# A change to a kernel

A Trainium2 kernel in raw Bass. Each change is traced through the code before it is run; then its result is given, and at the end why.

## The inputs

From the reference program:

~~~python
D_MODEL = 1024
BATCH = 1
SEQ = 256
DEPTH = 2
CHUNK = 64
Q_BLOCK = 128
RMS_EPS = 1e-6
LRU_WIDTH = D_MODEL // 2
LRU_BLOCKS = 8
LRU_BLOCK_DIM = LRU_WIDTH // LRU_BLOCKS
CONV_WIDTH = 4
LRU_C = 8.0
MLSTM_WIDTH = D_MODEL // 2
MLSTM_HEADS = 4
MLSTM_HEAD_DIM = MLSTM_WIDTH // MLSTM_HEADS
AB_IN_COLS = 2 * LRU_WIDTH + 4 * MLSTM_WIDTH + 2 * MLSTM_HEADS
AB_OUT_WIDTH = LRU_WIDTH + MLSTM_WIDTH
DIFF_HEADS = 8
DIFF_V_DIM = D_MODEL // DIFF_HEADS
DIFF_QK_DIM = DIFF_V_DIM // 2
DIFF_WIDTH = DIFF_HEADS * DIFF_V_DIM
N_GROUPS = 4
EXPERTS_PER_GROUP = 8
N_EXPERTS = N_GROUPS * EXPERTS_PER_GROUP
TOP_K = 2
EXPERT_FF = D_MODEL // 2
N_AB_LAYERS = (DEPTH + 1) // 2
N_DIFF_LAYERS = DEPTH // 2
kernel_name = 'chunk_causal_hybrid_rglru_mlstm_diffattn_hmoe'
~~~

The reference program's inputs, by name, type and shape:

~~~text
x: float32 [1, 256, 1024]
norm_mix_g: float32 [2, 1024]
norm_ffn_g: float32 [2, 1024]
ab_w_in: float32 [1, 1024, 3080]
ab_w_out: float32 [1, 1024, 1024]
lru_conv_w: float32 [1, 4, 512]
lru_conv_b: float32 [1, 512]
lru_w_r: float32 [1, 8, 64, 64]
lru_b_r: float32 [1, 512]
lru_w_i: float32 [1, 8, 64, 64]
lru_b_i: float32 [1, 512]
lru_lambda: float32 [1, 512]
mlstm_b_i: float32 [1, 4]
mlstm_b_f: float32 [1, 4]
mlstm_norm_g: float32 [1, 4, 128]
diff_w_qkv: float32 [1, 1024, 3072]
diff_w_o: float32 [1, 1024, 1024]
diff_lambda_q1: float32 [1, 64]
diff_lambda_k1: float32 [1, 64]
diff_lambda_q2: float32 [1, 64]
diff_lambda_k2: float32 [1, 64]
diff_norm_g: float32 [1, 8, 128]
moe_w_group: float32 [2, 1024, 4]
moe_b_group: float32 [2, 4]
moe_w_expert: float32 [2, 1024, 32]
moe_b_expert: float32 [2, 32]
moe_w_up: float32 [2, 32, 1024, 1024]
moe_w_down: float32 [2, 32, 512, 1024]
final_norm_g: float32 [1024]
~~~

## The kernel

This version passes the check below. Parts that the changes do not touch are left out, as marked.

~~~python
import math
from contextlib import ExitStack
import concourse.bass as bass
from concourse import mybir
F32 = mybir.dt.float32
I32 = mybir.dt.int32
ALU = mybir.AluOpType
ACT = mybir.ActivationFunctionType
AX = mybir.AxisListType
P = 128
D = 1024
KT = D // P
S = 256
TT = S // P
EPS = 1e-6
HALF = 512
NH = D // HALF
# ... lines 18 to 21 left out
MH = 4
K_SCALE = float(P) ** -0.5
CHUNK = 64
DH = 8
DQK = 64
Q_SCALE = float(DQK) ** -0.5
LAMBDA_INIT = 0.8 - 0.6 * math.exp(-0.3 * 1)
LAYERS = 2
NG = 4
EPG = 8
NE = NG * EPG
# ... lines 33 to 37 left out
GH = KT // 2
SLOTS = 8
SLOT = 4096
MIX_STEPS = 8
MOE_STEPS = KT + FT
LAYER_STEPS = MIX_STEPS + NB * MOE_STEPS
# ... lines 44 to 73 stand in the diff
        def sb(name, shape, dt=F32):
            return ctx.enter_context(nc.sbuf_tensor(name, shape, dt))
        def sem(name):
            return ctx.enter_context(nc.semaphore(name))
# ... lines 78 to 84 left out
        before = sb("before", [P, P])
# ... lines 86 to 92 left out
        b_route = sb("b_route", [P, LAYERS, NG + NE])
        w_block = sb("w_block", [P, 2, WT, P])
        b_if = sb("b_if", [32 + MH, 1])
# ... lines 96 to 102 stand in the diff
                n *= d
            v = arena[:, at:at + n]
            if len(dims) == 1:
                return v
            names = "abcd"[:len(dims)]
            return v.rearrange(f"p ({' '.join(names)}) -> p {' '.join(names)}",
                               **{c: d for c, d in zip(names, dims)})
# ... lines 110 to 121 left out
        yT = xs[:, :, :].rearrange("p a (b s) -> p (a b) s", s=S)
        gr = [sb(f"gr{n}", [MH, S]) for n in range(2)] + [yT[0:MH, WT + n, :] for n in range(4)]
# ... lines 124 to 134 stand in the diff
        sgt = view(2560, TT, P)
# ... lines 136 to 159 left out
        enm = small[:, 36:44]
        den = small[:, 44:52]
        den2 = small[:, 52:60]
# ... lines 163 to 171 stand in the diff
        psum = [ctx.enter_context(nc.psum_tensor(f"bank{n}", [P, HALF], F32)) for n in range(8)]
        den_ps = psum[5]
        num_ps = psum[6:8]
        o_ps = psum[4:8]
# ... lines 176 to 193 left out
        fill_full = [sem(f"fill_full{n}") for n in range(FILL_BANKS)]
        fill_free = [sem(f"fill_free{n}") for n in range(FILL_BANKS)]
# ... lines 196 to 226 left out
        soft_max = sem("soft_max")
        soft_exp = sem("soft_exp")
        diff_ready = sem("diff_ready")
        pv_done = sem("pv_done")
        on_squares = sem("on_squares")
        early_out = sem("early_out")
# ... lines 233 to 263 left out
        N_PARAMS = 3
# ... lines 265 to 280 stand in the diff
            return slot(step).rearrange("p (k n) -> p k n", k=KT)
        def slot_e(step):
            return slot(step).rearrange("p (e n) -> p e n", e=EB)
        def wait_slot(eng, step):
            eng.wait_ge(slot_loaded[step % SLOTS], 16 * (step // SLOTS + 1))
        block = ctx.enter_context(nc.Block())
        @block.sync
        def _(sp):
# ... lines 289 to 292 left out
            def mixer(layer, w_in, w_out, order):
                base = layer * LAYER_STEPS
# ... lines 295 to 302 left out
            def experts(layer):
                base = layer * LAYER_STEPS + MIX_STEPS
                with sp.Fori(0, NB // 2) as i:
                    for par in range(2):
                        e0 = i * (2 * EB) + par * EB
                        for n in range(MOE_STEPS):
# ... lines 309 to 311 left out
                            sp.wait_ge(steps_done, i * (2 * MOE_STEPS) + (base + j - SLOTS + 1))
# ... lines 313 to 340 left out
        def _(pool):
            steps = [0]
            def link(ins):
                steps[0] += 1
                ins.then_inc(pool_step, 1)
                pool.wait_ge(pool_step, steps[0])
# ... lines 347 to 349 left out
            pool.affine_select(out=ident[:, :], in_=ident[:, :], compare_op=ALU.not_equal, fill=1.0, base=0,
                               pattern=[[-1, P]], channel_multiplier=1).then_inc(ident_ready, 1)
            link(pool.memset(ones[:, :], 1.0))
            pool.affine_select(out=before[:, :], in_=ones[:, :], compare_op=ALU.is_gt, fill=0.0, base=0,
                               pattern=[[1, P]], channel_multiplier=-1)
            pool.affine_select(out=upto[:, :], in_=ones[:, :], compare_op=ALU.is_ge, fill=0.0, base=0,
                               pattern=[[1, P]], channel_multiplier=-1)
# ... lines 357 to 368 left out
            inverse_root(rstd)
# ... lines 370 to 387 stand in the diff
            inverse_root(rstd)
            inverse_root(rstd)
        @block.tensor
        def _(pe):
# ... lines 392 to 398 left out
            def feature_major(n):
                pe.wait_ge(xs_ready, TT * (n + 1))
                for i in range(4):
                    wait_free(pe, f"norm{n}.{i}")
                    full(turn_tiles(bank_of(f"norm{n}.{i}"), xs, i), f"norm{n}.{i}")
            def stream_turned(layer, fills):
                for i in fills:
# ... lines 406 to 408 left out
                    full(turn_tiles(bank_of(name), h, i), name)
# ... lines 410 to 417 stand in the diff
                            ins = pe.matmul(bank_of(name)[:, at:at + NG + NE], xT[:, k, t * P:(t + 1) * P],
# ... lines 419 to 421 left out
            def mix_end(layer, finish):
                finish(2)
                stream_turned(layer, (0, 1))
                finish(3)
                wait_free(pe, f"router{layer}")
                if layer == 0:
                    pe.wait_ge(params_loaded, 16 * N_PARAMS)
                router(layer, (0, 1))
                stream_turned(layer, (2, 3))
# ... lines 431 to 437 stand in the diff
                for i, name in enumerate(names, first):
# ... lines 439 to 481 left out
            for g, src in enumerate((gr[4], gr[5])):
                for t in range(TT):
                    at = (g * TT + t) * MH
# ... lines 485 to 497 left out
            def head_values(hd):
# ... lines 499 to 505 left out
                pe.matmul(den_ps[:, MH + hd:MH + hd + 1], pb[:, P:2 * P], ones[:, 0:1], start=True, stop=False)
# ... lines 507 to 513 stand in the diff
            head_scores(1)
# ... lines 515 to 523 left out
            def mix(layer, turn, ks):
                n, t = turn // TT, turn % TT
                for k in ks:
                    ins = pe.matmul(bank_of(f"mix{layer}.{turn}")[:, :], yT[:, k, t * P:(t + 1) * P],
                                    slot_k(layer * LAYER_STEPS + 6 + n)[:, k, :], start=(k == 0), stop=(k == KT - 1))
                return ins
            pe.wait_ge(ya_ready, 1)
            for turn in range(4):
                wait_slot(pe, 6 + turn // TT)
                wait_free(pe, f"mix0.{turn}")
# ... lines 534 to 547 left out
            def gather(g, buf, part):
                for k in range(GH):
                    kt = part * GH + k
# ... lines 551 to 555 left out
            def packed(layer, i, par):
                base = layer * LAYER_STEPS + MIX_STEPS
# ... lines 558 to 588 left out
                for n in range(FT):
                    j = par * MOE_STEPS + KT + n
                    pe.wait_ge(slot_loaded[j % SLOTS], i * (16 * 3) + 16 * ((base + j) // SLOTS + 1))
# ... lines 592 to 604 left out
            def experts(layer):
# ... lines 606 to 611 left out
                bank = bank_of(name)
                pe.matmul(bank[:, 0:NE], before[:, :], both[:, 0, :], start=True, stop=True)
                pe.matmul(bank[:, NE:2 * NE], ones[:, :], both[:, 0, :], start=True, stop=False)
# ... lines 615 to 623 stand in the diff
                for part in range(2):
                    gather(g, 0, part)
# ... lines 626 to 628 left out
            def dense(layer):
                pe.wait_ge(flag_ready, layer + 1)
                over = pe.value_load(flag[0:1, layer:layer + 1], min_val=0, max_val=1)
                with pe.If(over != 0):
                    pe.wait_ge(dense_h[layer], 2)
                    for i in range(4):
                        turn_tiles(psum[i], xs, i).then_inc(dense_turned[layer], 1)
# ... lines 636 to 660 left out
            s1 = LAYER_STEPS
            project_T(s1, ["dq0", "dq1"])
            project_T(s1 + 1, ["dk0", "dk1"])
            project_N(s1 + 2, ["dv0", "dv1"])
# ... lines 665 to 696 stand in the diff
                    name = f"dy{2 * half + i}"
                    wait_free(pe, name)
                    for c in range(2):
                        for t in range(TT):
                            k = 2 * i + c
# ... lines 702 to 739 stand in the diff
        def _(act):
# ... lines 741 to 758 left out
            def norm_squares(n, pieces=range(TT * NH)):
                for piece in pieces:
                    t, half = (piece % TT, piece // TT) if n in (1, 3) else (piece // NH, piece % NH)
                    if n == 0:
                        act.wait_ge(x_loaded[t], 16)
                    else:
                        act.wait_ge(h_ready, 4 * (n - 1) + piece + 1)
                    if n in (0, 1, 3) and piece >= 2:
                        act.wait_ge(squares, 4 * n + piece - 1)
                    bank = psum[6 + piece % 2] if n in (0, 1, 3) else acc[piece]
                    act.activation(bank[:, :], h[:, t, half * HALF:(half + 1) * HALF], ACT.Square,
                                   accum_out=ss[:, t, half:half + 1]).then_inc(squares, 1)
                    if n in (1, 3) and t == TT - 1:
                        act.sem_inc(steps_done, 1)
            def second_rows(root):
                act.wait_ge(root_ready, root)
                act.activation(xs[:, 1, :], h[:, 1, :], ACT.Copy, scale=rstd[:, 1:2]).then_inc(xs_ready, 1)
            def turned(n, i, at):
                name = f"norm{n}.{i}"
                wait_full(act, name)
                for c in range(2):
                    k = 2 * i + c
                    ins = act.activation(xT[:, k, :], bank_of(name)[:, c * S:(c + 1) * S], ACT.Copy,
                                         scale=cols[:, at + k:at + k + 1])
# ... lines 783 to 786 left out
            def step_done():
                act.sem_inc(steps_done, 1)
# ... lines 789 to 796 left out
            act.activation(l1b, l1a, ACT.Exp, scale=-1.0).then_inc(lam_exp, 1)
            act.wait_ge(f_abs, 1)
            act.activation(gr[2], gr[2], ACT.Exp, scale=-1.0).then_inc(f_exp, 1)
# ... lines 800 to 808 left out
            for j in range(WT):
                name = f"lru{j}"
                wait_full(act, name)
                act.activation(r_g[:, j, :], bank_of(name)[:, 0:S], ACT.Sigmoid, bias=cols[:, R_BR + j:R_BR + j + 1])
                free(act.activation(i_g[:, j, :], bank_of(name)[:, S:2 * S], ACT.Sigmoid,
# ... lines 814 to 820 stand in the diff
            act.wait_ge(lru_floor, 1)
# ... lines 822 to 829 left out
            act.activation(enm, am[:, 8:16], ACT.Exp).then_inc(enm_ready, 1)
            def head_exp(hd):
                act.wait_ge(w_arg, hd + 1)
                act.activation(wbuf[:, hd % 2, :], wbuf[:, hd % 2, :], ACT.Exp, scale=-1.0).then_inc(w_exp, 1)
# ... lines 834 to 845 left out
            act.activation(gt, gt, ACT.Tanh, scale=math.sqrt(2.0 / math.pi)).then_inc(gelu_tanh, 1)
# ... lines 847 to 850 left out
            def packed(layer, i, par):
# ... lines 852 to 859 left out
                act.activation(y_s[:, 0:HALF], hy[0][:, :], ACT.Copy).then_inc(y_act, 1)
            def experts(layer):
                n, at = 1 + 2 * layer, R_FFN + layer * KT
# ... lines 863 to 868 left out
                act.activation(rs[:, 10:20], rs[:, 0:10], ACT.Exp).then_inc(route_exp, 1)
# ... lines 870 to 872 left out
            def dense(layer):
                act.wait_ge(flag_ready, layer + 1)
                over = act.value_load(flag[0:1, layer:layer + 1], min_val=0, max_val=1)
                with act.If(over != 0):
                    with act.Fori(0, NE) as e:
                        for f in range(FT):
                            act.wait_ge(dense_gu[layer], e * FT + (f + 1))
                            act.wait_ge(dense_h[layer], e * FT + (f + 2))
                            act.activation(ovs, psum[f % 2][:, 0:S], ACT.Sigmoid).then_inc(dense_sig[layer], 1)
# ... lines 882 to 888 left out
            act.activation(lsum, lsum, ACT.Exp).then_inc(lsum_exp, 1)
            def attend_copy(name):
                kind, i = name[:2], int(name[2:])
                if kind == "dv":
                    copy_fill(dv[:, i % TT, (i // TT) * HALF:(i // TT + 1) * HALF], name)
                else:
                    copy_fill(pair(dq if kind == "dq" else dk, i), name)
                if i % 2:
# ... lines 897 to 935 stand in the diff
            dense(1)
            norm_squares(4)
        @block.vector
        def _(dve):
            steps = [0]
            roots = [0]
            def link(ins):
                steps[0] += 1
                ins.then_inc(dve_step, 1)
                dve.wait_ge(dve_step, steps[0])
# ... lines 946 to 955 left out
            def mean(dst, src, n):
                dve.tensor_scalar(dst, src, 1.0 / n, EPS, ALU.mult, ALU.add).then_inc(mean_ready, 1)
# ... lines 958 to 971 left out
            def turned(n, i, at):
                name = f"norm{n}.{i}"
                wait_full(dve, name)
                free(gained(bank_of(name), i, at), name)
# ... lines 976 to 982 stand in the diff
            lam_c = cols[:, R_LAM:R_LAM + WT]
# ... lines 984 to 990 left out
            dve.wait_ge(gates_loaded, 16 * GATE_LOADS)
# ... lines 992 to 998 stand in the diff
            log1p(tabs, mmax, a_row)
            link(dve.tensor_scalar(fgr[:, :], fgr[:, :], -1.0, 0.0, ALU.mult, ALU.max))
            link(dve.tensor_tensor(fgr[:, :], fgr[:, :], tabs, ALU.add))
# ... lines 1002 to 1008 left out
            link(dve.tensor_tensor(l1a, l1a, l1b, ALU.add))
# ... lines 1010 to 1016 stand in the diff
                    src = xpad[:, j, w:w + S]
                    if w == TAPS - 1:
                        ins = dve.tensor_scalar(xc[:, j, :], src, cw, cols[:, R_CB + j:R_CB + j + 1], ALU.mult, ALU.add)
# ... lines 1020 to 1038 left out
            link(ins)
            gt = yT[:, 0:WT, :].rearrange("p a s -> p (a s)")
# ... lines 1041 to 1047 stand in the diff
            def gelu_product():
                dve.wait_ge(gelu_tanh, 1)
                link(dve.scalar_tensor_tensor(out=ga_f, in0=gt, scalar=1.0, in1=ga_f, op0=ALU.add, op1=ALU.mult))
                dve.scalar_tensor_tensor(out=gt, in0=ga_f, scalar=0.5, in1=xc_f, op0=ALU.mult, op1=ALU.mult)\
                    .then_inc(ya_ready, 1)
# ... lines 1053 to 1059 stand in the diff
                bank = bank_of(name)
                if hd >= 2:
                    dve.wait_ge(p_ready, hd - 1)
# ... lines 1063 to 1069 stand in the diff
                dve.wait_ge(w_exp, hd + 1)
# ... lines 1071 to 1074 left out
                if hd >= 2:
# ... lines 1076 to 1082 stand in the diff
            head_args(0)
# ... lines 1084 to 1108 left out
            dve.tensor_tensor(yb_v, yb_v, hss.unsqueeze(2).broadcast_to([P, 8, P]), ALU.mult).then_inc(yb_ready, 1)
            for i in range(2):
# ... lines 1111 to 1117 stand in the diff
            ins.then_inc(yT_ready, 1)
            def residual(layer):
                for n in range(NH):
                    for t in range(TT):
# ... lines 1122 to 1128 stand in the diff
                        hh = h[:, t, n * HALF:(n + 1) * HALF]
# ... lines 1130 to 1136 stand in the diff
                turned(1 + 2 * layer, 2, R_FFN + layer * KT)
# ... lines 1138 to 1146 left out
            def route(layer):
# ... lines 1148 to 1154 left out
                for t in range(TT):
                    at = t * (NG + NE)
                    ins = dve.scalar_tensor_tensor(out=lg[:, t, :], in0=bank_of(name)[:, at:at + NG + NE],
# ... lines 1158 to 1164 stand in the diff
                first_max(mg, gl, best, NG)
                mg_e = mg.unsqueeze(3).broadcast_to([P, TT, NG, EPG])
# ... lines 1167 to 1177 left out
                dve.tensor_tensor(both, m1, m2, ALU.add).then_inc(picked, 1)
# ... lines 1179 to 1204 left out
            def weigh(e0, g, b):
                dve.wait_ge(sel_ready, g + 1)
                dve.tensor_tensor(selg, sel, gates[:, :, bass.ds(e0, EB)].unsqueeze(3)
                                  .broadcast_to([P, TT, EB, CAP]), ALU.mult).then_inc(selg_ready, 1)
                dve.wait_ge(selg_ready, b + 1)
            def take_gathered(layer, g, buf, part):
                at = R_FFN + layer * KT + part * GH
# ... lines 1212 to 1235 left out
            def dense(layer):
                dve.wait_ge(flag_ready, layer + 1)
                over = dve.value_load(flag[0:1, layer:layer + 1], min_val=0, max_val=1)
                with dve.If(over != 0):
                    dve.memset(ovs, 0.0).then_inc(dense_h[layer], 2)
                    dve.memset(small[:, 132:133], 0.0).then_inc(dense_add[layer], 2)
                    for i in range(4):
                        dve.wait_ge(dense_turned[layer], i + 1)
                        gained(psum[i], i, R_FFN + layer * KT).then_inc(dense_x[layer], 1)
                    with dve.Fori(0, NE) as e:
                        for f in range(FT):
                            dve.wait_ge(dense_sig[layer], e * FT + (f + 1))
                            dve.tensor_tensor(ovs, ovs, psum[f % 2][:, 0:S], ALU.mult).then_inc(dense_mul[layer], 1)
# ... lines 1249 to 1251 left out
                        for n in range(TT * NH):
                            t, half = n // NH, n % NH
                            dve.wait_ge(dense_y[layer], e * 4 + (n + 1))
                            hh = h[:, t, half * HALF:(half + 1) * HALF]
                            dve.scalar_tensor_tensor(out=hh, in0=psum[2 + n % 2][:, :],
                                                     scalar=extra[:, t, bass.ds(e, 1)], in1=hh, op0=ALU.mult,
                                                     op1=ALU.add).then_inc(dense_add[layer], 1)
                    dve.wait_ge(dense_add[layer], 4 * NE + 2)
            def experts(layer):
# ... lines 1261 to 1269 left out
                for t in range(TT):
                    for half in range(NH):
                        hh = h[:, t, half * HALF:(half + 1) * HALF]
                        dve.tensor_tensor(hh, acc[t * NH + half][:, :], hh, ALU.add).then_inc(h_ready, 1)
# ... lines 1274 to 1284 left out
            link(dve.tensor_tensor(nlam, lsum[:, 1:2], lsum[:, 0:1], ALU.subtract))
# ... lines 1286 to 1321 stand in the diff
                    for name in ("dy0", "dy1"):
# ... lines 1323 to 1328 left out
            def head_turned(half):
                for i in range(2):
                    k = 4 * half + 2 * i
                    name = f"dy{2 * half + i}"
# ... lines 1333 to 1351 stand in the diff
            head_turned(1)
# ... lines 1353 to 1378 left out
def kernel(**inputs):
# ... lines 1380 to 1384 left out
    for name, a in laid_out(inputs).items():
        a = np.ascontiguousarray(a)
        arrays[f"in_{name}"] = a
        args.append(nc.dram_tensor(f"in_{name}", a.shape, mybir.dt.from_np(a.dtype), kind="ExternalInput").ap())
# ... lines 1389 to 1392 left out
~~~

## The check

Each version is built for the chip and then run in the instruction-level simulator with its race detector on. The run must end, and the outputs must be finite and agree with the reference within bounds. A version can fail by a data race, a semaphore race, a deadlock, NaN or inf, wrong values, a read of memory that it has not written, or a refusal by the build. The simulator fills memory that was never written with NaN and refuses most reads of bytes that still belong to an earlier tile.

## Change 1, to the kernel above

~~~diff
--- before.py
+++ after.py
@@ -44,30 +44,44 @@
 FILL_BANKS = 4
 R_MIX, R_FFN, R_CW, R_CB, R_BR, R_BI, R_LAM, R_MNG, R_DNG = 0, 16, 32, 48, 52, 56, 60, 64, 68
 NR = 76
-UNITS = TT * DH
-ATTEND = ("S0 S1 P0 S2 V0 P1 S3 V1 P2 S4 V2 S5 V3 P3 S6 V4 P4 S7 V5 P5 S8 V6 S9 V7 S10 V8 S11 V9 TA S12 V10 OA "
-          "S13 V11 S14 V12 S15 V13 V14 V15").split()
+ATTEND = ("S0 S1 P0 T0 S2 V0 P1 T1 S3 V1 P2 T2 P3 V2 T3 P4 V3 QA S4 S5 P5 MA T4 S6 V4 TA T5 S7 V5 DA O0 T6 O1 V6 "
+          "T7 O2 V7 O3").split()
 PIECES = ["dq2", "dq3", "dk2", "dk3", "dv2", "dv3"]
 def attend_fills():
     for x in ATTEND:
         if x == "TA":
             yield from ("dy0", "dy1")
+        elif x in ("O2", "O3"):
+            yield f"mix1.{x[1]}"
         elif x[0] == "S":
-            yield from (f"ds{x[1:]}.0", f"ds{x[1:]}.1")
-        elif x[0] == "V":
-            yield f"dt{x[1:]}"
+            yield from (f"ds{x[1]}.0", f"ds{x[1]}.1")
+        elif x[0] == "T":
+            yield f"dt{x[1]}"
         elif x[0] == "P":
-            yield PIECES[int(x[1:])]
+            yield PIECES[int(x[1])]
 FILLS = (
     ["columns"] + [f"norm0.{i}" for i in range(4)] + ["gates", "xa0", "xa1", "q0", "q1"]
     + [f"lru{j}" for j in range(WT)] + ["k0", "k1", "v0", "v1", "cols_am", "mmax0", "sc0", "ga0", "mmax1", "sc1", "ga1",
                                         "mmax2", "sc2", "o0", "mmax3", "sc3", "o1"]
     + [f"mix0.{i}" for i in range(4)] + ["norm1.0", "norm1.1", "router0", "norm1.2", "norm1.3", "rank0"]
     + [f"norm2.{i}" for i in range(4)] + [f"{x}{i}" for x in ("dq", "dk", "dv") for i in range(2)]
-    + list(attend_fills()) + ["dy2", "dy3", "mix1.2", "mix1.3"]
-    + ["norm3.0", "norm3.1", "router1", "norm3.2", "norm3.3", "rank1"]
+    + list(attend_fills()) + ["dy2", "dy3", "end mix1.2", "norm3.0", "norm3.1", "end mix1.3", "router1", "norm3.2",
+                              "norm3.3", "rank1"]
 )
-TURN = {name: n for n, name in enumerate(FILLS)}
+HELD = ("mix1.2", "mix1.3")
+def assign():
+    rested, count, bank, nth = list(range(FILL_BANKS)), [0] * FILL_BANKS, {}, {}
+    for name in FILLS:
+        if name.startswith("end "):
+            rested.append(bank[name[4:]])
+            continue
+        b = bank[name] = rested.pop(0)
+        nth[name] = count[b]
+        count[b] += 1
+        if name not in HELD:
+            rested.append(b)
+    return bank, nth
+BANK, NTH = assign()
 def build(nc, x, param_rows, gate_bias, block_weights, route_weights, route_bias, lambda_vectors, ab_w_in, ab_w_out,
           diff_w_qkv, diff_w_o, moe_w_up, moe_w_down, final_norm_g, out):
     with ExitStack() as ctx:
@@ -96,7 +110,7 @@
         lam_rows = sb("lam_rows", [P, 4, DQK])
         small = sb("small", [P, 136])
         flag = sb("flag", [1, LAYERS], I32)
-        arena = sb("arena", [P, 10560])
+        arena = sb("arena", [P, 10624])
         def view(at, *dims):
             n = 1
             for d in dims:
@@ -124,11 +138,13 @@
         dq = view(0, DH, S)
         dk = view(2048, DH, S)
         dv = view(4096, TT, D)
-        sp_ = view(6144, 2, 2, S)
-        dif = view(7168, 2, S)
-        dT = view(7680, 2, S)
-        dist = view(8192, TT, S)
-        on = view(8704, TT, HALF)
+        KEYS = [slice(t * P, t * P + (t + 1) * P) for t in range(TT)]
+        SEEN = sum(t + 1 for t in range(TT))
+        sp_ = view(6144, 2, 2, SEEN * P)
+        dif = view(7680, 2, SEEN * P)
+        dT = view(8448, 2, SEEN * P)
+        dist = view(9216, SEEN * P)
+        on = view(9600, TT, HALF)
         xg = view(0, 2, KT, P)
         sel = view(2048, TT, EB, CAP)
         selg = view(2304, TT, EB, CAP)
@@ -163,9 +179,7 @@
         hss = small[:, 60:68]
         lsum = small[:, 68:70]
         nlam = small[:, 70:71]
-        mx = small[:, 72:76]
-        sums = small[:, 76:80]
-        rsum = small[:, 80:84]
+        mx, sums, rsum = small[:, 20:28], small[:, 28:36], small[:, 36:44]
         oss = small[:, 84:100]
         dng2 = small[:, 100:108]
         minus_half = small[:, 108:124]
@@ -265,16 +279,18 @@
         GATE_LOADS = 3
         BLOCKS = 4
         def bank_of(name):
-            return psum[TURN[name] % FILL_BANKS]
+            return psum[BANK[name]]
         def wait_full(eng, name):
-            eng.wait_ge(fill_full[TURN[name] % FILL_BANKS], TURN[name] // FILL_BANKS + 1)
+            eng.wait_ge(fill_full[BANK[name]], NTH[name] + 1)
         def wait_free(eng, name):
-            if TURN[name] >= FILL_BANKS:
-                eng.wait_ge(fill_free[TURN[name] % FILL_BANKS], TURN[name] // FILL_BANKS)
+            if NTH[name] > 0:
+                eng.wait_ge(fill_free[BANK[name]], NTH[name])
+        def wait_read(eng, name):
+            eng.wait_ge(fill_free[BANK[name]], NTH[name] + 1)
         def full(ins, name):
-            ins.then_inc(fill_full[TURN[name] % FILL_BANKS], 1)
+            ins.then_inc(fill_full[BANK[name]], 1)
         def free(ins, name):
-            ins.then_inc(fill_free[TURN[name] % FILL_BANKS], 1)
+            ins.then_inc(fill_free[BANK[name]], 1)
         def slot(step):
             return ring[:, step % SLOTS, :]
         def slot_k(step):
@@ -370,18 +386,20 @@
             inverse_root(rstd)
             pool.wait_ge(h_ready, 8)
             for t in range(TT):
+                nk = (t + 1) * P
                 for n, sign in enumerate((1, -1)):
-                    part = sp_[:, n, t, :]
-                    link(pool.iota(part, pattern=[[sign, S]], base=-sign * t * P, channel_multiplier=-sign,
+                    part = sp_[:, n, t, 0:nk]
+                    link(pool.iota(part, pattern=[[sign, nk]], base=-sign * t * P, channel_multiplier=-sign,
                                    allow_small_or_imprecise_dtypes=True))
                     link(pool.affine_select(out=part, in_=part, compare_op=ALU.is_gt, fill=0.0, base=sign * t * P,
-                                            pattern=[[-sign, S]], channel_multiplier=sign))
-                link(pool.tensor_tensor(dist[:, t, :], sp_[:, 0, t, :], sp_[:, 1, t, :], ALU.add))
+                                            pattern=[[-sign, nk]], channel_multiplier=sign))
+                link(pool.tensor_tensor(dist[:, KEYS[t]], sp_[:, 0, t, 0:nk], sp_[:, 1, t, 0:nk], ALU.add))
             for t in range(TT):
                 for c in range(P // CHUNK):
-                    seen = t * P + (c + 1) * CHUNK
-                    if seen < S:
-                        ins = pool.memset(dist[c * CHUNK:(c + 1) * CHUNK, t, seen:S], -1e30)
+                    seen = (c + 1) * CHUNK
+                    if seen < P:
+                        ins = pool.memset(dist[c * CHUNK:(c + 1) * CHUNK, KEYS[t].stop - P + seen:KEYS[t].stop],
+                                          -1e30)
             ins.then_inc(dist_ready, 1)
             for half in range(2):
                 inverse_root(oss[:, 8 * half:8 * half + 8])
@@ -410,8 +428,7 @@
             def router(layer, fills):
                 name = f"router{layer}"
                 for i in fills:
-                    turn = TURN[f"norm{1 + 2 * layer}.{i}"]
-                    pe.wait_ge(fill_free[turn % FILL_BANKS], turn // FILL_BANKS + 1)
+                    wait_read(pe, f"norm{1 + 2 * layer}.{i}")
                     for k in (2 * i, 2 * i + 1):
                         for t in range(TT):
                             at = t * (NG + NE)
@@ -431,7 +448,7 @@
                 full(router(layer, (2, 3)), f"router{layer}")
             def xT_complete(n):
                 for i in range(4):
-                    pe.wait_ge(fill_free[TURN[f"norm{n}.{i}"] % FILL_BANKS], TURN[f"norm{n}.{i}"] // FILL_BANKS + 1)
+                    wait_read(pe, f"norm{n}.{i}")
             def project_T(step, names, first=0):
                 wait_slot(pe, step)
                 w = slot_k(step)
@@ -507,7 +524,7 @@
                 pe.matmul(den_ps[:, MH + hd:MH + hd + 1], pb[:, 2 * P:3 * P], ones[:, 0:1], start=False,
                           stop=True).then_inc(num_done, 1)
             for name in ("q0", "q1", "k0", "k1", "v0", "v1"):
-                pe.wait_ge(fill_free[TURN[name] % FILL_BANKS], TURN[name] // FILL_BANKS + 1)
+                wait_read(pe, name)
             pe.wait_ge(consts_ready, 1)
             head_scores(0)
             project_T(4, ["ga0"])
@@ -615,9 +632,9 @@
                 pe.matmul(bank[:, NE:2 * NE], before[:, :], both[:, 1, :], start=False, stop=True)
                 pe.matmul(bank[:, 2 * NE:3 * NE], ones[:, :], both[:, 0, :], start=True, stop=False)
                 full(pe.matmul(bank[:, 2 * NE:3 * NE], ones[:, :], both[:, 1, :], start=False, stop=True), name)
+                fills = [n for n in FILLS[:FILLS.index(name) + 1] if n in BANK]
                 for b in range(FILL_BANKS):
-                    last = max(t for t in range(TURN[name] + 1) if t % FILL_BANKS == b)
-                    pe.wait_ge(fill_free[b], last // FILL_BANKS + 1)
+                    wait_read(pe, [n for n in fills if BANK[n] == b][-1])
                 g = layer * (NB + 1)
                 pe.wait_ge(xs_ready, TT * (2 * layer + 2))
                 pe.wait_ge(sel_ready, g + 1)
@@ -665,32 +682,34 @@
             def piece(i):
                 project = (project_T, project_T, project_N)[i // 2]
                 project(s1 + 3 + i // 2, [PIECES[i]], first=i % 2)
-            def unit_scores(u):
-                hd, t = u // TT, u % TT
-                nk = (t + 1) * P
+            def unit_scores(hd):
                 for c in range(2):
-                    name = f"ds{u}.{c}"
+                    name = f"ds{hd}.{c}"
                     wait_free(pe, name)
-                    full(pe.matmul(bank_of(name)[:, 0:nk], dq[c * DQK:(c + 1) * DQK, hd, t * P:(t + 1) * P],
-                                   dk[c * DQK:(c + 1) * DQK, hd, 0:nk], start=True, stop=True), name)
-            def unit_values(u):
-                hd, t = u // TT, u % TT
-                name = f"dt{u}"
+                    for t in range(TT):
+                        ins = pe.matmul(bank_of(name)[:, KEYS[t]], dq[c * DQK:(c + 1) * DQK, hd, t * P:(t + 1) * P],
+                                        dk[c * DQK:(c + 1) * DQK, hd, 0:(t + 1) * P], start=True, stop=True)
+                    full(ins, name)
+            def unit_turned(hd):
+                name = f"dt{hd}"
                 wait_free(pe, name)
-                pe.wait_ge(diff_ready, u + 1)
-                for kt in range(t + 1):
-                    ins = pe.transpose(bank_of(name)[:, kt * P:(kt + 1) * P], dif[:, u % 2, kt * P:(kt + 1) * P],
+                pe.wait_ge(diff_ready, hd + 1)
+                for kt in range(SEEN):
+                    ins = pe.transpose(bank_of(name)[:, kt * P:(kt + 1) * P], dif[:, hd % 2, kt * P:(kt + 1) * P],
                                        ident[:, :])
                 full(ins, name)
-                pe.wait_ge(fill_free[TURN[name] % FILL_BANKS], TURN[name] // FILL_BANKS + 1)
+            def unit_values(hd):
+                wait_read(pe, f"dt{hd}")
                 at = (hd % 4) * P
-                for kt in range(t + 1):
-                    ins = pe.matmul(o_ps[(hd // 4) * TT + t][:, at:at + P], dT[:, u % 2, kt * P:(kt + 1) * P],
-                                    dv[:, kt, hd * P:(hd + 1) * P], start=(kt == 0), stop=(kt == t))
+                for t in range(TT):
+                    for kt in range(t + 1):
+                        ins = pe.matmul(o_ps[(hd // 4) * TT + t][:, at:at + P],
+                                        dT[:, hd % 2, (t + kt) * P:(t + kt + 1) * P],
+                                        dv[:, kt, hd * P:(hd + 1) * P], start=(kt == 0), stop=(kt == t))
                 ins.then_inc(pv_done, 1)
             def copied(names):
                 for name in names:
-                    pe.wait_ge(fill_free[TURN[name] % FILL_BANKS], TURN[name] // FILL_BANKS + 1)
+                    wait_read(pe, name)
             def turn_heads(half):
                 pe.wait_ge(on_ready, half + 1)
                 for i in range(2):
@@ -702,38 +721,43 @@
                             ins = pe.transpose(bank_of(name)[:, c * S + t * P:c * S + (t + 1) * P],
                                                on[:, t, k * P:(k + 1) * P], ident[:, :])
                     full(ins, name)
-            def open_out(ks):
-                for t in range(TT):
-                    for k in ks:
-                        ins = pe.matmul(o_ps[t][:, :], yT[:, k, t * P:(t + 1) * P], slot_k(s1 + 6)[:, k, :],
-                                        start=(k == 0), stop=(k == KT - 1))
+            def early(t, ks):
+                for k in ks:
+                    ins = pe.matmul(o_ps[t][:, :], yT[:, k, t * P:(t + 1) * P], slot_k(s1 + 6)[:, k, :],
+                                    start=(k == 0), stop=(k == KT - 1))
                 return ins
             copied(["dq0", "dq1", "dk0", "dk1", "dv0", "dv1"])
             for x in ATTEND:
+                i = int(x[1]) if x[1].isdigit() else None
                 if x == "TA":
                     turn_heads(0)
-                elif x == "OA":
+                elif x[0] == "P":
+                    piece(i)
+                elif x[0] == "S":
+                    if i == DH // 2:
+                        copied(["dq2", "dq3", "dk2", "dk3"])
+                    unit_scores(i)
+                elif x[0] == "T":
+                    unit_turned(i)
+                elif x[0] == "V":
+                    if i == DH // 2:
+                        copied(["dv2", "dv3"])
+                    unit_values(i)
+                elif x in ("O0", "O1"):
                     copied(["dy0", "dy1"])
                     wait_slot(pe, s1 + 6)
-                    open_out(range(KT // 2))
-                elif x[0] == "P":
-                    piece(int(x[1:]))
-                elif x[0] == "S":
-                    if x == "S8":
-                        copied(["dq2", "dq3", "dk2", "dk3"])
-                    unit_scores(int(x[1:]))
-                else:
-                    if x == "V8":
-                        copied(["dv2", "dv3"])
-                    unit_values(int(x[1:]))
+                    early(i, range(KT // 2))
+                elif x in ("O2", "O3"):
+                    wait_slot(pe, s1 + 7)
+                    wait_free(pe, f"mix1.{i}")
+                    mix(1, i, range(KT // 2))
             turn_heads(1)
             copied(["dy2", "dy3"])
-            open_out(range(KT // 2, KT)).then_inc(early_out, 1)
-            wait_slot(pe, s1 + 7)
-            def whole(turn):
-                wait_free(pe, f"mix1.{turn}")
-                full(mix(1, turn, range(KT)), f"mix1.{turn}")
-            mix_end(1, whole)
+            early(0, range(KT // 2, KT)).then_inc(early_out, 1)
+            early(1, range(KT // 2, KT)).then_inc(early_out, 1)
+            def rest(turn):
+                full(mix(1, turn, range(KT // 2, KT)), f"mix1.{turn}")
+            mix_end(1, rest)
             experts(1)
             dense(1)
         @block.scalar
@@ -814,7 +838,7 @@
                                     bias=cols[:, R_BI + j:R_BI + j + 1]), name)
             for j in range(WT):
                 name = f"lru{j}"
-                act.wait_ge(fill_free[TURN[name] % FILL_BANKS], TURN[name] // FILL_BANKS + 1)
+                wait_read(act, name)
             for j in range(WT):
                 ins = act.activation(r_g[:, j, :], r_g[:, j, :], ACT.Tanh, scale=c4[:, j:j + 1])
             ins.then_inc(lru_tanh, 1)
@@ -897,39 +921,35 @@
                     step_done()
             for name in ("dq0", "dq1", "dk0", "dk1", "dv0", "dv1"):
                 attend_copy(name)
-            def unit_exp(u):
-                nk = (u % TT + 1) * P
-                act.wait_ge(soft_max, u + 1)
-                for c in range(2):
-                    ins = act.activation(sp_[:, u % 2, c, 0:nk], sp_[:, u % 2, c, 0:nk], ACT.Exp, scale=Q_SCALE,
-                                         bias=mx[:, 2 * (u % 2) + c:2 * (u % 2) + c + 1],
-                                         accum_out=sums[:, 2 * (u % 2) + c:2 * (u % 2) + c + 1])
+            def unit_exp(hd):
+                b = hd % 2
+                act.wait_ge(soft_max, hd + 1)
+                for t in range(TT):
+                    for c in range(2):
+                        n = 4 * b + 2 * t + c
+                        w = sp_[:, b, c, KEYS[t]]
+                        ins = act.activation(w, w, ACT.Exp, scale=Q_SCALE, bias=mx[:, n:n + 1],
+                                             accum_out=sums[:, n:n + 1])
                 ins.then_inc(soft_exp, 1)
-            def unit_turn(u):
-                nk = (u % TT + 1) * P
-                name = f"dt{u}"
-                wait_full(act, name)
-                free(act.activation(dT[:, u % 2, 0:nk], bank_of(name)[:, 0:nk], ACT.Copy), name)
             def head_squares(half):
-                act.wait_ge(pv_done, UNITS // 2 * (half + 1))
+                act.wait_ge(pv_done, DH // 2 * (half + 1))
                 for t in range(TT):
                     for hd in range(4):
                         c = 8 * half + 4 * t + hd
-                        ins = act.activation(on[:, t, hd * P:(hd + 1) * P], o_ps[half * TT + t][:, hd * P:(hd + 1) * P], ACT.Square,
-                                             accum_out=oss[:, c:c + 1])
+                        ins = act.activation(on[:, t, hd * P:(hd + 1) * P], o_ps[half * TT + t][:, hd * P:(hd + 1) * P],
+                                             ACT.Square, accum_out=oss[:, c:c + 1])
                 ins.then_inc(on_squares, 1)
-            unit_exp(0)
-            unit_exp(1)
             for x in ATTEND:
-                if x[0] == "P":
-                    attend_copy(PIECES[int(x[1:])])
-                elif x[0] == "V":
-                    u = int(x[1:])
-                    unit_turn(u)
-                    if u + 2 < UNITS:
-                        unit_exp(u + 2)
-                    if u == UNITS // 2 - 1:
-                        head_squares(0)
+                if x == "QA":
+                    head_squares(0)
+                elif x[0] == "P":
+                    attend_copy(PIECES[int(x[1])])
+                elif x[0] == "S":
+                    unit_exp(int(x[1]))
+                elif x[0] == "T" and x != "TA":
+                    name = f"dt{x[1]}"
+                    wait_full(act, name)
+                    free(act.activation(dT[:, int(x[1]) % 2, :], bank_of(name)[:, 0:SEEN * P], ACT.Copy), name)
             head_squares(1)
             experts(1)
             act.dma_start(fg, final_norm_g.partition_broadcast(P)).then_inc(fgain_loaded, 16)
@@ -976,7 +996,7 @@
             dve.memset(xpad[:, :, 0:TAPS - 1], 0.0)
             wait_full(dve, "columns")
             free(dve.tensor_copy(cols[:, :], bank_of("columns")[:, 0:NR]), "columns")
-            dve.wait_ge(fill_free[TURN["columns"] % FILL_BANKS], 1)
+            wait_read(dve, "columns")
             dve.sem_inc(cols_ready, 1)
             norm_mean(0)
             first_rows()
@@ -992,7 +1012,7 @@
             dve.tensor_scalar(ig[:, :], bank_of(name)[0:MH, 0:S], b_if[0:MH, :], None, ALU.add)
             free(dve.tensor_scalar(fgr[:, :], bank_of(name)[32:32 + MH, 0:S], b_if[32:32 + MH, :], None, ALU.add),
                  name)
-            dve.wait_ge(fill_free[TURN[name] % FILL_BANKS], TURN[name] // FILL_BANKS + 1)
+            wait_read(dve, name)
             dve.scalar_tensor_tensor(out=tabs, in0=fgr[:, :], scalar=-1.0, in1=fgr[:, :], op0=ALU.mult,
                                      op1=ALU.max).then_inc(f_abs, 1)
             dve.wait_ge(f_exp, 1)
@@ -1010,7 +1030,7 @@
             link(dve.tensor_scalar(c4, l1a, LRU_C / 2, None, ALU.mult))
             for i in range(2):
                 name = f"xa{i}"
-                dve.wait_ge(fill_free[TURN[name] % FILL_BANKS], TURN[name] // FILL_BANKS + 1)
+                wait_read(dve, name)
             for w in range(TAPS - 1, -1, -1):
                 for j in range(WT):
                     cw = cols[:, R_CW + w * WT + j:R_CW + w * WT + j + 1]
@@ -1041,7 +1061,7 @@
             def gelu_argument():
                 for i in range(2):
                     name = f"ga{i}"
-                    dve.wait_ge(fill_free[TURN[name] % FILL_BANKS], TURN[name] // FILL_BANKS + 1)
+                    wait_read(dve, name)
                 link(dve.tensor_tensor(gt, ga_f, ga_f, ALU.mult))
                 link(dve.tensor_scalar(gt, gt, 0.044715, 1.0, ALU.mult, ALU.add))
                 dve.tensor_tensor(gt, gt, ga_f, ALU.mult).then_inc(gelu_in, 1)
@@ -1053,7 +1073,7 @@
             name = "cols_am"
             wait_full(dve, name)
             free(dve.tensor_copy(am, bank_of(name)[:, 0:16]), name)
-            dve.wait_ge(fill_free[TURN[name] % FILL_BANKS], TURN[name] // FILL_BANKS + 1)
+            wait_read(dve, name)
             def head_args(hd):
                 name = f"mmax{hd}"
                 wait_full(dve, name)
@@ -1063,7 +1083,7 @@
                 dve.tensor_scalar(wbuf[:, hd % 2, 0:S], bank[:, 0:S], am[:, hd:hd + 1], 0.0, ALU.subtract, ALU.max)
                 free(dve.tensor_scalar(wbuf[:, hd % 2, S:S + P], bank[:, P:S], am[:, MH + hd:MH + hd + 1], 0.0,
                                        ALU.subtract, ALU.max), name)
-                dve.wait_ge(fill_free[TURN[name] % FILL_BANKS], TURN[name] // FILL_BANKS + 1)
+                wait_read(dve, name)
                 dve.tensor_copy(lrow[:, 0:1], am[:, 0:1]).then_inc(w_arg, 1)
             def head_weights(hd):
                 name = f"sc{hd}"
@@ -1076,7 +1096,7 @@
                     dve.wait_ge(num_done, hd - 1)
                 free(dve.scalar_tensor_tensor(out=pbuf[:, hd % 2, :], in0=bank_of(name)[:, 0:S + P], scalar=K_SCALE,
                                               in1=w, op0=ALU.mult, op1=ALU.mult), name)
-                dve.wait_ge(fill_free[TURN[name] % FILL_BANKS], TURN[name] // FILL_BANKS + 1)
+                wait_read(dve, name)
                 dve.tensor_copy(lrow[:, 1:2], am[:, 0:1]).then_inc(p_ready, 1)
             dve.tensor_copy(lrow[:, 2:3], am[:, 0:1]).then_inc(am_cols, 1)
             dve.wait_ge(consts_ready, 1)
@@ -1111,7 +1131,7 @@
                 dve.wait_ge(yb_full, i + 1)
                 for c in range(2):
                     hd = 2 * i + c
-                    dve.wait_ge(fill_free[TURN[f"o{i}"] % FILL_BANKS], TURN[f"o{i}"] // FILL_BANKS + 1)
+                    wait_read(dve, f"o{i}")
                     ins = dve.scalar_tensor_tensor(out=yT[:, WT + hd, :], in0=yb_ps[i][:, c * S:(c + 1) * S],
                                                    scalar=cols[:, R_MNG + hd:R_MNG + hd + 1], in1=so[:, hd, :],
                                                    op0=ALU.mult, op1=ALU.mult)
@@ -1122,7 +1142,7 @@
                         early = layer == 1 and n == 0
                         name = f"mix{layer}.{2 * n + t}"
                         if early:
-                            dve.wait_ge(early_out, 1)
+                            dve.wait_ge(early_out, t + 1)
                         else:
                             wait_full(dve, name)
                         bank = o_ps[t] if early else bank_of(name)
@@ -1130,7 +1150,7 @@
                         dve.tensor_tensor(hh, bank[:, :], hh, ALU.add).then_inc(h_ready, 1)
                         if not early:
                             dve.wait_ge(h_ready, 8 * layer + 2 * n + t + 1)
-                            dve.sem_inc(fill_free[TURN[name] % FILL_BANKS], 1)
+                            dve.sem_inc(fill_free[BANK[name]], 1)
                         if n == 1 and t == 0:
                             turned(1 + 2 * layer, 0, R_FFN + layer * KT)
                 norm_mean(1 + 2 * layer)
@@ -1158,7 +1178,7 @@
                                                    scalar=rstd[:, t:t + 1], in1=b_route[:, layer, :],
                                                    op0=ALU.mult, op1=ALU.add)
                 free(ins, name)
-                dve.wait_ge(fill_free[TURN[name] % FILL_BANKS], TURN[name] // FILL_BANKS + 1)
+                wait_read(dve, name)
                 gl = lg[:, :, 0:NG]
                 link(dve.tensor_reduce(rs2[:, :, 0], gl, AX.X, ALU.max))
                 link(dve.tensor_tensor(ex[:, :, 0:NG], gl, bc(best, NG), ALU.subtract))
@@ -1286,36 +1306,40 @@
             link(dve.tensor_scalar(nlam, nlam, LAMBDA_INIT, None, ALU.subtract))
             link(dve.tensor_scalar(dng2, cols[:, R_DNG:R_DNG + DH], 1.0 - LAMBDA_INIT, None, ALU.mult))
             dve.wait_ge(dist_ready, 1)
-            def unit_max(u):
-                hd, t = u // TT, u % TT
-                nk = (t + 1) * P
+            def unit_max(hd):
+                b = hd % 2
                 slope = 2.0 ** (-8.0 * (hd + 1) / DH) / Q_SCALE
-                if u >= 2:
-                    dve.wait_ge(diff_ready, u - 1)
+                if hd >= 2:
+                    dve.wait_ge(diff_ready, hd - 1)
                 for c in range(2):
-                    name = f"ds{u}.{c}"
+                    name = f"ds{hd}.{c}"
                     wait_full(dve, name)
-                    ins = dve.scalar_tensor_tensor(out=sp_[:, u % 2, c, 0:nk], in0=dist[:, t, 0:nk], scalar=slope,
-                                                   in1=bank_of(name)[:, 0:nk], op0=ALU.mult, op1=ALU.add)
-                    free(ins, name)
+                    free(dve.scalar_tensor_tensor(out=sp_[:, b, c, :], in0=dist, scalar=slope,
+                                                  in1=bank_of(name)[:, 0:SEEN * P], op0=ALU.mult, op1=ALU.add), name)
                 for c in range(2):
-                    name = f"ds{u}.{c}"
-                    dve.wait_ge(fill_free[TURN[name] % FILL_BANKS], TURN[name] // FILL_BANKS + 1)
-                m = mx[:, 2 * (u % 2):2 * (u % 2) + 2]
-                link(dve.tensor_reduce(m, sp_[:, u % 2, :, 0:nk], AX.X, ALU.max))
+                    wait_read(dve, f"ds{hd}.{c}")
+                m = mx[:, 4 * b:4 * b + 4]
+                for t in range(TT):
+                    ins = dve.tensor_reduce(m[:, 2 * t:2 * t + 2], sp_[:, b, :, KEYS[t]], AX.X, ALU.max)
+                link(ins)
                 dve.tensor_scalar(m, m, -Q_SCALE, None, ALU.mult).then_inc(soft_max, 1)
-            def unit_diff(u):
-                nk = (u % TT + 1) * P
-                b = u % 2
-                dve.wait_ge(soft_exp, u + 1)
-                r = rsum[:, 2 * b:2 * b + 2]
-                link(dve.reciprocal(r, sums[:, 2 * b:2 * b + 2]))
-                link(dve.tensor_tensor(r[:, 1:2], r[:, 1:2], nlam, ALU.mult))
-                if u >= 2:
-                    dve.wait_ge(fill_full[TURN[f"dt{u - 2}"] % FILL_BANKS], TURN[f"dt{u - 2}"] // FILL_BANKS + 1)
-                link(dve.tensor_scalar(dif[:, b, 0:nk], sp_[:, b, 0, 0:nk], r[:, 0:1], None, ALU.mult))
-                dve.scalar_tensor_tensor(out=dif[:, b, 0:nk], in0=sp_[:, b, 1, 0:nk], scalar=r[:, 1:2],
-                                         in1=dif[:, b, 0:nk], op0=ALU.mult, op1=ALU.add).then_inc(diff_ready, 1)
+            def unit_diff(hd):
+                b = hd % 2
+                dve.wait_ge(soft_exp, hd + 1)
+                r = rsum[:, 4 * b:4 * b + 4]
+                link(dve.reciprocal(r, sums[:, 4 * b:4 * b + 4]))
+                link(dve.tensor_tensor(r[:, 1:4:2], r[:, 1:4:2], nlam.broadcast_to([P, 2]), ALU.mult))
+                if hd >= 2:
+                    wait_full(dve, f"dt{hd - 2}")
+                for t in range(TT):
+                    ins = dve.tensor_scalar(dif[:, b, KEYS[t]], sp_[:, b, 0, KEYS[t]], r[:, 2 * t:2 * t + 1], None,
+                                            ALU.mult)
+                link(ins)
+                for t in range(TT):
+                    ins = dve.scalar_tensor_tensor(out=dif[:, b, KEYS[t]], in0=sp_[:, b, 1, KEYS[t]],
+                                                   scalar=r[:, 2 * t + 1:2 * t + 2], in1=dif[:, b, KEYS[t]],
+                                                   op0=ALU.mult, op1=ALU.add)
+                ins.then_inc(diff_ready, 1)
             def head_scale(half):
                 wait_root()
                 if half == 1:
@@ -1333,19 +1357,18 @@
                     wait_full(dve, name)
                     free(dve.tensor_tensor(yT[:, k:k + 2, :], bank_of(name)[:, :].rearrange("p (a s) -> p a s", a=2),
                                            dng2[:, k:k + 2].unsqueeze(2).broadcast_to([P, 2, S]), ALU.mult), name)
-            unit_max(0)
-            unit_max(1)
-            for u in range(UNITS):
-                unit_diff(u)
-                if u == UNITS // 2 + 2:
-                    head_turned(0)
-                if u + 2 < UNITS:
-                    unit_max(u + 2)
-                if u == UNITS // 2:
+            for x in ATTEND:
+                if x == "MA":
                     dve.wait_ge(on_squares, 1)
                     mean(oss[:, 0:8], oss[:, 0:8], P)
-                if u == UNITS // 2 + 1:
+                elif x == "TA":
                     head_scale(0)
+                elif x == "DA":
+                    head_turned(0)
+                elif x[0] == "S":
+                    unit_max(int(x[1]))
+                elif x[0] == "T":
+                    unit_diff(int(x[1]))
             dve.wait_ge(on_squares, 2)
             mean(oss[:, 8:16], oss[:, 8:16], P)
             head_scale(1)
~~~

### Trace

1. The hunks, in order.
 - FILLS: a new `ATTEND`; `HELD`, `assign()`, `BANK`, `NTH` replace `TURN`.
 - Arena 10560 to 10624 columns. `KEYS`, `SEEN`; a wider `sp_`; new places for `dif`, `dT`, `dist`, `on`.
 - `mx`, `sums`, `rsum` move to `small[:, 20:44]`.
 - Helpers use `BANK`/`NTH`; new `wait_read` on `fill_free`.
 - GpSimd: iota and select of width `nk`, mask memsets in packed `dist`.
 - PE: `router`, `xT_complete` and head waits renamed; rank wait over `BANK`; per-head `unit_scores`, `unit_turned`, `unit_values`; `early`, O0 to O3, `rest`.
 - ScalarE: per-head `unit_exp`, `head_squares` at 4 per half, loop over `ATTEND`.
 - VectorE: `wait_read` renames, `early_out` at t + 1, per-head `unit_max` and `unit_diff`, loop over `ATTEND` with MA, TA, DA.

2. Banks. Before the attention fills no name is held, so `rested` is a plain rotation. The count is 1 + 4 + 5 + 4 + 17 + 4 + 6 + 4 + 6 = 51 names (columns; norm0; gates to q1; lru; k0 to o1; mix0; norm1 to rank0; norm2; dq/dk/dv). `ds0.0` has index 51, bank 3. Continuing: ds0.1 is 52, ds1 53-54, dq2 55, dt0 56, ds2 57-58, dq3 59, dt1 60, ds3 61-62, dk2 63, dt2 64, dk3 65, dt3 66, dv2 67, ds4 68-69, ds5 70-71, dv3 72, dt4 73, ds6 74-75, dy0 76, dy1 77, dt5 78, ds7.0 79, ds7.1 80, dt6 81, dt7 82, mix1.2 83, mix1.3 84. Bank is index mod 4 and `NTH` is index // 4 up to here.

3. Held banks. mix1.2 takes bank 3 and mix1.3 bank 0, leaving [1, 2]: dy2 is 1, dy3 is 2. After `end mix1.2`, norm3.0 is 1 and norm3.1 is 2. After `end mix1.3`, router1 is 3, norm3.2 is 1, norm3.3 is 2, rank1 is 0. No other fill enters bank 3 or 0 between the two halves of a mix group, so no `start=True` clears the `has_written` bits of the open group; by the Trainium skill's PSUM page such a clear covers the whole 2 KiB bank. This closes.

4. Shapes. `KEYS[0]` is 0:128, `KEYS[1]` is 128:384, `SEEN` is 3. sp_ 6144 + 1536 = 7680, dif + 768 = 8448, dT + 768 = 9216, dist + 384 = 9600, on + 1024 = 10624, exactly the arena. Scores write 128 and 256 columns, in one bank of 512. `dT[:, hd % 2, (t + kt) * P...]` gives block 0 for t = 0 and blocks 1, 2 for t = 1, matching the transposes. The masks land at 64:128 and 320:384, that is keys 64:128 and 192:256 for the first 64 rows. The indices are right. Other arena views of layer 0 that may overlap the moved `dist` and the wider `sp_`, and the owners of `small[:, 20:36]`, are left out.

5. Double buffers. Does `unit_max(2)` overwrite `sp_[:, 0]` too early? `dve.wait_ge(diff_ready, hd - 1)` waits for `unit_diff(0)`, and T0 stands before S2; T5 stands before S7 likewise. `dif` is guarded by `wait_full(dve, f"dt{hd - 2}")`. `dT` for head 2 is written after dt2 is full, and PE runs V0 before T2; the tensor engine page states that matmuls complete in program order. `mx`, `sums` and `rsum` use n = 4b + 2t + c throughout, and `r[:, 1:4:2]` picks 1 and 3, the c = 1 entries. These close.

6. Order between queues. All three engines walk the same `ATTEND`. First trips: S0 is PE scores, VectorE `unit_max(0)`, ScalarE exp. T0 is VectorE `unit_diff(0)` (soft_exp 1), PE transposes (diff_ready 1), ScalarE copy. V0 waits for that copy. S2 needs banks 1 and 2 free from ds1, read by VectorE at S1. Middle: QA waits `pv_done` 4, which V0 to V3 supply; MA waits on_squares 1 from QA. So far each wait points to an earlier item or to the producer side of the same item.

7. The late trips, with bank waits included. At TA, VectorE runs `head_scale(0)`, PE runs `turn_heads(0)`: dy0 into bank 0 (previous dv3, freed by ScalarE at P5), dy1 into bank 1 (previous dt4, freed by ScalarE at T4). Who frees dy0? The read is `free(dve.tensor_tensor(yT[:, k:k + 2, :], bank_of(name)...` in `head_turned(0)`, which VectorE now runs under `elif x == "DA"`.

8. Next, T5: dt5 is bank 2, previous ds6.0, freed at S6. S7: ds7.0 is bank 3, previous ds6.1, freed at S6. Then ds7.1 is bank 0 with `NTH` 20, so PE issues `wait_ge(fill_free[0], 20)`. The twentieth free of bank 0 is that of fill number 19 on it, dy0. Does VectorE reach DA before needing ds7.1? Its list is TA, T5, S7, DA. At S7, `unit_max(7)` runs `wait_full(dve, "ds7.1")`, which is `fill_full[0]` at 21. PE raises it only by the matmul behind its own wait for 20 on `fill_free[0]`.

9. The cycle is therefore: PE in `unit_scores(7)`, c = 1, waits for dy0 to be read; VectorE must pass `unit_max(7)` before `head_turned(0)`; `unit_max(7)` waits for ds7.1 from PE. Could the starting offset be miscounted? It does not matter: dy0, dy1, dt5, ds7.0, ds7.1 are five consecutive unheld fills over four banks, so ds7.1 always shares dy0's bank. Could another increment supply the missing count? Each fill is freed once, and later fills of that bank are freed only after ds7.1. The other inc, `dve.sem_inc(fill_free[BANK[name]], 1)`, is in `residual`, later on the same blocked VectorE queue. The removed loop called `head_turned(0)` before `unit_max(12)`, and no such placement survives here.

10. Remaining places. O0 waits for dy0 and dy1 through `copied`, so overwriting `o_ps[0]` follows `head_scale(0)`. `early_out` at 1 and 2 matches the two `early` completions. The mix1.2 and mix1.3 halves use `slot_k(s1 + 7)` after `wait_slot`. None of these is reached.

11. Weighing. The circular wait at S7 involves only printed lines, has no timing in it and holds on every schedule. The unseen arena and `small` neighbours are only possible faults. The forecast is that the run stops with PE on `fill_free[0]` and VectorE on `fill_full[0]`, ScalarE waiting behind for `soft_max` 8: a deadlock.

Verdict before the run: it deadlocks (chance of passing: 3 in 100).

### Result

The version deadlocked.

~~~text
DeadlockException: Deadlock detected!
simulate(): machine quiescent with 42 timeline(s) still parked — deadlock:
  core 0 I-1890: parked on SemWait { wait: SyncWait { sync_type: semaphore, id: 126, ant_name: Some("fill_free0"), wait_mode: sem_ge_imm, wait_value: Some(20), wait_reg: None }, receive_overhead_ns: 29 }
  core 0 I-2828: parked on SemWait { wait: SyncWait { sync_type: semaphore, id: 161, ant_name: Some("soft_max"), wait_mode: sem_ge_imm, wait_value: Some(8), wait_reg: None }, receive_overhead_ns: 8 }
[cut]
~~~

## Trying a fix

Steps 8 and 9 found it: `fill_free0` at 20 is PE waiting for dy0's read before ds7.1, and `soft_max` at 8 is ScalarE's `unit_exp(7)`. The message is cut before VectorE's wait. `head_turned(0)` must precede `unit_max(7)`; only VectorE acts on DA, so its place suffices.

~~~diff
--- before.py
+++ after.py
@@ -45,5 +45,5 @@
 R_MIX, R_FFN, R_CW, R_CB, R_BR, R_BI, R_LAM, R_MNG, R_DNG = 0, 16, 32, 48, 52, 56, 60, 64, 68
 NR = 76
-ATTEND = ("S0 S1 P0 T0 S2 V0 P1 T1 S3 V1 P2 T2 P3 V2 T3 P4 V3 QA S4 S5 P5 MA T4 S6 V4 TA T5 S7 V5 DA O0 T6 O1 V6 "
+ATTEND = ("S0 S1 P0 T0 S2 V0 P1 T1 S3 V1 P2 T2 P3 V2 T3 P4 V3 QA S4 S5 P5 MA T4 S6 V4 TA T5 DA S7 V5 O0 T6 O1 V6 "
           "T7 O2 V7 O3").split()
 PIECES = ["dq2", "dq3", "dk2", "dk3", "dv2", "dv3"]
~~~

PE fills dy0 and dy1 at TA, before its T5 and S7, so VectorE can read both at DA and bank 0 reaches 20 frees. dt6 then reuses dy1's bank and mix1.3 reuses ds7.1's, both freed in time. DA yields no fill, so `BANK` and `NTH` stay as they were. The remaining risk is a fault hidden behind the deadlock, in the held mix banks or in left-out neighbours of the moved arena views. Chance of passing: 85 in 100.

The patched version passed the check.

The run confirms that reading `dy0` and `dy1` at DA before S7 ends the deadlock, and that nothing behind it fails the check; the patched version was not run on a chip. The patch cures the cycle. It gives up only the freedom of VectorE to add `ds7.0` into `sp_` before it reads `dy0` and `dy1`. DA directly after TA would also put the read before S7, untried.

## Why change 1 failed

The deciding rule is in the code: a bank's previous reader must not stand, in its own queue, behind a wait for that bank's next fill. Before the change, VectorE called `head_turned(0)` at u = 10, ahead of `unit_max(12)`, the first scores filled after `dy0`. A chip would hang too: the circular wait is in the program, and the Trainium skill's page on debugging hangs names unsatisfiable waits as a cause.

The trace in hindsight. The forecast of a deadlock was right, and steps 8 and 9 decided it; the value 20 that they derive is the one in the message. Step 4 left the layer 0 neighbours of the arena and of `small[:, 20:36]` open because their lines are left out. The patched version keeps those placements and passed, which settles them for the check only. The held banks of step 3 are also unchanged in the patched version. No second fault was claimed, and none showed.

To carry over. When fills rotate over few banks and several engines walk one schedule, find for each fill the previous fill of its bank, and check that its reader comes earlier in that engine's queue than any wait that depends on the new fill, directly or through another engine. Do this again for each item that reads a bank without claiming one, such as DA here.
